# A change to a kernel

A Trainium2 kernel in raw Bass. Each change is traced through the code before it is run; then its result is given, and at the end why.

## The inputs

From the reference program:

~~~python
D_MODEL = 1024
BATCH = 1
SEQ = 256
DEPTH = 2
N_MEM = 256
HEAD_DIM = 64
N_MEM_HEADS = 4
MEM_WIDTH = N_MEM_HEADS * HEAD_DIM
CONV_WIDTH = D_MODEL - MEM_WIDTH
CONV_K = 3
N_Q_HEADS = CONV_WIDTH // HEAD_DIM
N_KV_HEADS = 4
GROUP = N_Q_HEADS // N_KV_HEADS
Q_WIDTH = N_Q_HEADS * HEAD_DIM
KV_WIDTH = N_KV_HEADS * HEAD_DIM
A_PROJ = 3 * CONV_WIDTH + MEM_WIDTH
B_PROJ = Q_WIDTH + MEM_WIDTH
WINDOW = 128
BLOCK = 128
REL_BUCKETS = 32
REL_MAX_DIST = 128
D_FF = ((8 * D_MODEL + 3 * 256 - 1) // (3 * 256)) * 256
N_A = DEPTH // 2
N_B = DEPTH - N_A
EPS = 1e-5
N_MIXERS = 2
N_ML_LAYERS = (DEPTH + 1) // 2
N_NSA_LAYERS = DEPTH // 2
RMS_EPS = 1e-6
LN_EPS = 1e-6
NEG_INF = -1e30
ML_INNER = 2 * D_MODEL
ML_HEADS = 4
ML_DH = ML_INNER // ML_HEADS
ML_CONV = 4
ML_QKV_BLK = 4
ML_NBLK = ML_INNER // ML_QKV_BLK
ML_CHUNK = 64
NSA_HEADS = 16
NSA_GROUPS = 4
NSA_HPG = NSA_HEADS // NSA_GROUPS
NSA_DK = 64
NSA_DV = 64
NSA_INNER = NSA_HEADS * NSA_DV
ROPE_DIM = NSA_DK // 4
def setup_inputs(seed=0):
    out = dict(first_inputs(seed))
    for name, value in second_inputs(seed + 1).items():
        if name != "x":
            out[name + "_2"] = value
    return out
def setup_inputs(seed=0):
    import zlib
    import numpy as np
    out = dict(_drawn_inputs(seed))
    spreads = {}
    factors = {'kv_norm': 3.934,
     'b_sinks': 6.75,
     'mem_norm': 7.967,
     'ml_conv_b_2': 3.077,
     'ml_ln_w_2': 5.395,
     'ml_skip_2': 8.0,
     'nsa_norm_2': 8.0,
     'nsa_b_gate_2': 8.0,
     'nsa_cmp_pe_2': 4.659,
     'final_norm_2': 2.957}
    for name, (base, spread) in spreads.items():
        noise = np.random.default_rng([zlib.crc32(name.encode()), seed]).standard_normal(out[name].shape)
        drawn = base * np.exp(spread * noise) if base else spread * noise
        out[name] = __import__('jax').numpy.asarray(drawn.astype(out[name].dtype))
    for name, factor in factors.items():
        out[name] = (out[name] * factor).astype(out[name].dtype)
    return out
~~~

## The kernel

This version passes the check below. Parts that the changes do not touch are left out, as marked.

~~~python
from contextlib import ExitStack
import numpy as np
import concourse.bass as bass
from concourse import mybir
F32 = mybir.dt.float32
F32R = mybir.dt.float32r
ALU = mybir.AluOpType
ACT = mybir.ActivationFunctionType
AX_X = mybir.AxisListType.X
P = 128
T = 256
D = 1024
KC = D // P
# ... lines 14 to 16 left out
FC = DFF // P
# ... lines 18 to 22 left out
ML_CH = 16
ML_SCALE = 512 ** -0.5
NCMP = 15
# ... lines 26 to 28 left out
COLS = {}
# ... lines 30 to 41 left out
def _plan(entries, banks):
    global _units
    out = {}
    for i, e in enumerate(entries):
        if e[0] == "out":
            out[e] = _units
            _units += 1
            continue
        bank = banks[len(out) % len(banks)] if isinstance(banks, list) else banks(e)
        last = [c.n for c in _chunks if c.bank == bank]
        c = Chunk(_units, len(_chunks), bank, last[-1] + 1 if last else 0)
# ... lines 53 to 58 left out
A_PRE = [("qm", 0), ("qm", 1)] + _trip(0) + [("K", 0, 0), ("K", 0, 1), ("V", 0)]
A_FILL = [_trip(1), [("K", 1, 0), ("K", 1, 1)], _trip(2), [("V", 1)], _trip(3), _trip(4), _trip(5)]
B_PRE = [("K", 0), ("K", 1), ("V", 0), ("q", 0), ("q", 1)]
# ... lines 62 to 74 stand in the diff
PA_OUT = _plan(OUT_ORDER, [])
PF0 = _plan(FFN_ORDER, _ffn_bank)
PB = _plan(B_PRE + _flat(B_FILL), [1, 3, 7])
PB_OUT = _plan(OUT_ORDER, [])
PF1 = _plan(FFN_ORDER, _ffn_bank)
# ... lines 80 to 82 left out
    kind, c = e
# ... lines 84 to 89 left out
PN = _plan(N_PRE, [5, 6, 7])
PN.update(_plan(_flat(N_FILL), [7]))
PN_OUT = _plan(OUT_ORDER, [])
UNITS = _units
Z_BEFORE = [(2, 4), (5, 7), (8, 10), (11, 14)]
Z_BEHIND = [(4, 5), (7, 8), (10, 11), (14, 14)]
TASKS = ([("mem", 0, i) for i in range(4)] + [("swa", 0, i) for i in range(12)]
# ... lines 97 to 102 stand in the diff
Y_FFN1 = Y_B + 8
Y_ML = Y_FFN1 + FC
Y_N = Y_ML + ML_CH
Y_OF_PAIR = [Y_A_SLOTS.index(6), Y_A_SLOTS.index(7)] + [Y_B + i for i in range(8)] + [Y_N + i for i in range(8)]
# ... lines 107 to 111 left out
def swa_head(i):
    c, par = i // 2, i % 2
    return 3 * (2 * (c // 3) + par) + c % 3
def nsa_head(i):
    c, par = i // 2, i % 2
    return 4 * (2 * (c // 4) + par) + c % 4
def build(nc, xT, memT, stream, cols_d, ident_d, causal_d, bias_d, swamask_d, rope_d, perm_d, sel_d, bd_d, wif_d,
          gatew_d, w1_d, w2_d, out):
    with ExitStack() as ctx:
# ... lines 121 to 125 left out
        def region(nbytes):
            at = top[0]
# ... lines 128 to 130 left out
        def place(name, at, shape, dt=F32):
            return nc.alloc_sbuf_tensor_at(name, shape, dt, offset=base + at)
        def own(name, shape, dt=F32):
            n = int(np.prod(shape[1:])) * 4
            return place(name, region(n), shape, dt)
# ... lines 136 to 140 left out
        hxa = place("hxa", hxa_at, [P, KC, 2, T], F32R)
# ... lines 142 to 144 left out
        R = own("R", [P, T])
        Rm = own("Rm", [P, T])
        std = own("std", [P, T])
        cols = own("cols", [P, NCOLS])
        ident = own("ident", [P, P])
        ones = own("ones", [P, P])
        causal = own("causal", [P, P])
        rope = own("rope", [P, 2, T])
        perm = own("perm", [P, P])
        sel4 = own("sel4", [4, 4, P])
        w2 = own("w2", [P, 2, HD])
        eps = own("eps", [P, 3])
        gain2 = own("gain2", [P, KC])
        rcol = own("rcol", [P, 2])
        nmax = own("nmax", [P, 2, 6])
        sums = own("sums", [P, 2, 6])
        coef = own("coef", [P, 2, 6])
        esink = own("esink", [P, 2, 2])
        gates = own("gates", [P, 2, 48])
        gcol = own("gcol", [P, 2, 4])
        vbar = own("vbar", [P, 2])
        gwh = own("gwh", [P, KC, 48], F32R)
        gwl = own("gwl", [P, KC, 48], F32R)
        A = region(16384)
        B = region(16384)
        C = region(17792)
        Dr = region(16384)
        E = region(16384)
        F = region(12 * 384 * 4)
        y = place("y", A, [P, 8, 2, T], F32R)
        hxb = place("hxb", C, [P, KC, 2, T], F32R)
        mem = place("mem", Dr + 8192, [P, KC, T])
        hxm = place("hxm", B, [P, KC, 2, T], F32R)
        gatew = place("gatew", E + 13824, [P, KC, 48])
# ... lines 179 to 192 left out
        prob = place("prob", C, [P, 3, 800])
        pT = place("pT", C + 9600, [P, 2, 1024])
        biasm = place("biasm", F, [P, 12, 384])
# ... lines 196 to 243 left out
        def col(name, i=0, n=1, rows=slice(0, P)):
            if name == "final1*ml":
                return gain2[:, i:i + 1]
            a = COLS[name][0] + i
            return cols[rows, a:a + n]
# ... lines 249 to 253 left out
        proj_taken = sem("proj_taken")
        consts_set = sem("consts_set")
        sq_summed, rt_ready, coef_ready, probs2_ready = (
            sem("sq_summed"), sem("rt_ready"), sem("coef_ready"), sem("probs2_ready"))
# ... lines 258 to 264 left out
        silu_ready, prod_ready, yhi_ready, y_ready = (
            sem("silu_ready"), sem("prod_ready"), sem("yhi_ready"), sem("y_ready"))
        bias_ready = sem("bias_ready")
        scores_ready, rowmax_ready, exp_ready, probs_ready, turned, pT_copied, pT2_copied, head_out = (
            sem("scores_ready"), sem("rowmax_ready"), sem("exp_ready"), sem("probs_ready"), sem("turned"),
# ... lines 270 to 286 left out
        dve_chain, act_chain = sem("dve_chain"), sem("act_chain")
# ... lines 288 to 298 left out
        class Chain:
            def __init__(self, eng, s):
                self.eng, self.sem, self.n, self.loop = eng, s, 0, 0
            def __call__(self, ins):
                ins.then_inc(self.sem, 1)
# ... lines 304 to 307 left out
        def _(sp):
# ... lines 309 to 315 left out
            sp.dma_start(mem[:], memT).then_inc(mem_landed, 16)
# ... lines 317 to 321 left out
            sp.dma_start(biasm[:], bias_d).then_inc(bias_landed, 16)
# ... lines 323 to 332 left out
        def _(pe):
# ... lines 334 to 339 left out
            def project_to(u, s, bank, free, hx, first=None):
                if free is not None:
                    pe.wait_ge(proj_taken, free)
# ... lines 343 to 351 left out
            def project_tokens(c, hx):
                if c.free:
                    pe.wait_ge(proj_taken, c.free)
# ... lines 355 to 370 left out
            def accumulate(u, s, yk, first, last):
                weights(u)
                for n in range(KC):
                    mm = three(ps[:, n // 2, n % 2 * T:n % 2 * T + T], s % RING, slice(n * P, n * P + P), y,
                               (slice(None), yk, 0), (slice(None), yk, 1), start=(first and n % 2 == 0), stop=last)
                    if last and n % 2 == 1 and n < KC - 1:
                        mm.then_inc(acc_done, 1)
                mm.then_inc(unit_done, 1)
# ... lines 379 to 382 left out
                mm.then_inc(sumsq_ready, 1)
            def turn_r(r, norm, bank):
                pe.wait_ge(rms_ready, norm + 1)
# ... lines 386 to 407 stand in the diff
                        project(plan[e], hxm if e[0] == "K" else hx)
            def scores(t):
                kind, layer, i = TASKS[t]
                c, par = i // 2, i % 2
                rows = slice(HD * par, HD * par + HD)
                if t >= 2:
                    pe.wait_ge(exp_ready, t - 1)
                pe.wait_ge(proj_taken, NEEDS[kind, layer, c])
                sa = ps[:, 2 * (t % 2), :]
                sb = ps[:, 2 * (t % 2) + 1, :]
                if kind == "mem":
                    qc = (6 + c) if layer == 1 else c
# ... lines 420 to 436 left out
                mm.then_inc(scores_ready, 1)
            def turn(t):
                kind, layer, i = TASKS[t]
                pe.wait_ge(probs_ready, t + 1)
                if kind == "nsa":
                    pe.wait_ge(probs2_ready, t - NSA[0] + 1)
                    pe.wait_ge(pT_copied, t)
                    if t > NSA[0]:
                        pe.wait_ge(pT2_copied, t - NSA[0])
                elif t >= 2:
                    pe.wait_ge(pT_copied, t - 1)
                pr = prob[:, t % 3, :]
# ... lines 449 to 463 left out
            def head(t):
                kind, layer, i = TASKS[t]
# ... lines 466 to 470 left out
                elif par == 0 and pair >= 1:
                    pe.wait_ge(y_ready, Y_OF_PAIR[pair - 1] + 1)
# ... lines 473 to 476 left out
                if kind == "mem":
                    if layer == 0:
                        pe.wait_ge(proj_taken, PA["V", 0].n + 1)
# ... lines 480 to 483 left out
                elif kind == "swa":
# ... lines 485 to 487 left out
                else:
                    pe.wait_ge(pT2_copied, t - NSA[0] + 1)
# ... lines 490 to 492 left out
                    pe.matmul(o1, vs[:, 1, gc], pt[:, T:T + P], start=False, stop=False)
                    pe.matmul(o, vw[:, 0, gc], pt[:, 512:512 + T], start=False, stop=False)
                    pe.matmul(o1, vw[:, 1, gc], pt[:, 512 + T:896], start=False, stop=False)
# ... lines 496 to 505 stand in the diff
                project(plan["up", 0], hxa)
                sumsq(0, norm)
                project(plan["g", 1], hxa)
                project(plan["up", 1], hxa)
                pe.wait_ge(y_ready, y0 + 1)
                accumulate(u0 + 4, u0 + 4, 0, True, False)
                with pe.Fori(0, (FC - 2) // 2) as i:
                    for j in range(2):
                        s = u0 + 5 + 3 * j
                        n = 4 * i + (n0 + 4 + 2 * j)
                        project_to(RING * i + s, s, 4 + 2 * j, n - 3, hxa)
                        project_to(RING * i + (s + 1), s + 1, 5 + 2 * j, n - 2, hxa)
                        pe.wait_ge(y_ready, 2 * i + (y0 + 2 + j))
                        accumulate(RING * i + (s + 2), s + 2, 1 - j, False, False)
                pe.wait_ge(y_ready, y0 + FC)
                last = u0 + 3 * FC - 1
                accumulate(last, last, (FC - 1) % 2, False, True)
            pe.wait_ge(consts_set, 1)
            for j, e in enumerate(A_PRE):
                if e[0] == "V":
                    project_tokens(PA[e], hxm)
                elif e[0] == "K":
                    project(PA[e], hxm, 8 if e == ("K", 0, 0) else None)
                else:
                    project(PA[e], hxa, 0 if j == 0 else None)
                if j == 1:
                    sumsq(0, 0)
                if e == ("K", 0, 0):
                    sumsq(2, 1)
# ... lines 535 to 543 stand in the diff
            sumsq(0, 3)
            turn_r(R, 3, 4)
# ... lines 546 to 554 stand in the diff
                if c >= 2:
                    pe.wait_ge(qk_copied, c - 1)
                pe.matmul(ps[:, c % 2, 0:T], bdqk[:, 0, c, :], xconv[:, c, :], start=True, stop=True)
# ... lines 558 to 577 left out
            for c in range(ML_CH + 2):
# ... lines 579 to 593 left out
                if c == 3:
                    pe.wait_ge(proj_taken, PM["z", Z_EARLY[1]].n + 1)
# ... lines 596 to 645 left out
            def ml_out(a, b):
                for c in range(a, b):
                    pe.wait_ge(y_ready, Y_ML + c + 1)
# ... lines 649 to 651 left out
            for h in range(ML_HEADS):
# ... lines 653 to 658 left out
                if h == ML_HEADS - 1:
                    pe.wait_ge(proj_taken, PM["z", Z_LATE - 1].n + 1)
# ... lines 661 to 663 left out
            def rope_turn(r, bank, at):
                e = (("ks", 0), ("ks", 1), ("kw", 0), ("kw", 1))[r] if r < 4 else ("q", r - 4)
                pe.wait_ge(proj_taken, PN[e].n + 1)
                if 2 <= r < 6:
                    pe.wait_ge(q_roped, r - 1)
                src = (ks[:, 0, :], ks[:, 1, :], kw[:, 0, :], kw[:, 1, :])[r] if r < 4 else nq[:, r - 4, :]
                pe.matmul(ps[:, bank, at:at + T], perm[:], src, start=True, stop=True).then_inc(q_turned, 1)
# ... lines 671 to 692 left out
            for j, e in enumerate(N_PRE):
# ... lines 694 to 708 left out
                if j == 9:
                    pe.wait_ge(gw_ready, 1)
                    pe.wait_ge(proj_taken, PN["vs",].n + 1)
                    for st in range(2):
                        tok = slice(st * P, st * P + P)
                        for k in range(KC):
                            o = ps[:, 4, 64 + st * 48:64 + st * 48 + 48]
                            pe.matmul(o, hxa[:, k, 0, tok], gwh[:, k, :], start=(k == 0), stop=False)
                            pe.matmul(o, hxa[:, k, 1, tok], gwh[:, k, :], start=False, stop=False)
                            mm = pe.matmul(o, hxa[:, k, 0, tok], gwl[:, k, :], start=False, stop=(k == KC - 1))
                    mm.then_inc(glog_done, 1)
                if j == 11:
                    rope_turn(4, 0, 0)
                    pe.wait_ge(glog_ready, 1)
                    compress_out(0)
            rope_turn(5, 3, 0)
# ... lines 725 to 732 stand in the diff
            link = Chain(act, act_chain)
            def split(v):
                if v >= RING:
                    act.wait_ge(unit_done, v - RING + 1)
                act.wait_ge(landed[v % RAW], 16 * (v // RAW + 1))
                act.activation(wh[:, v % RING, :], raw[:, v % RAW, :], ACT.Copy).then_inc(wh_ready, 1)
            def ahead(u):
                if u + AHEAD < UNITS:
                    split(u + AHEAD)
            def ahead_in_loop(i, s):
# ... lines 743 to 745 left out
                act.activation(wh[:, v % RING, :], raw[:, v % RAW, :], ACT.Copy).then_inc(wh_ready, 1)
            def ahead_of(c, e):
                ahead(c.u)
                if e[0] in ("V", "vs", "vw"):
                    ahead(c.u + 1)
            def squares(src, rnd=None):
                for p in range(4):
                    if rnd is not None:
# ... lines 754 to 756 left out
            def highs(src, hx, gain, rnd=None):
                for k in range(KC):
                    if rnd is not None and k % 2 == 0:
                        act.wait_ge(x_ready, 4 * rnd + k // 2 + 1)
                    act.activation(hx[:, k, 0, :], src[:, k, :], ACT.Copy, scale=col(gain, k)).then_inc(hi_ready, 1)
            def root(norm, e, bank=0):
# ... lines 763 to 769 stand in the diff
                    if i - DRAIN >= a and (i - DRAIN) % 2 == 1:
                        head_high(i - DRAIN)
                    if a <= i - 2 < b and TASKS[a][0] == "nsa":
                        normalise_window(i - 2)
                    if a <= i - 1 < b:
                        exps(i - 1)
                    for e in (fills[i - a - 1] if 1 <= i - a <= len(fills) else []):
                        if e[0] == "c":
                            high(t_y[:], e[1], e[1])
                        if e[0] == "z":
                            act.wait_ge(proj_taken, plan[e].n + 1)
                            act.activation(n_e[:, e[1] % 2, :], zs[:, e[1], :], ACT.Exp, scale=-1.0)\
# ... lines 782 to 787 stand in the diff
                if t >= 3:
                    act.wait_ge(turned, t - 2)
                b = t % 2
                sa = ps[:, 2 * b, :]
                sb = ps[:, 2 * b + 1, :]
                def one(dst, src, j):
                    return act.activation(prob[:, t % 3, dst], src, ACT.Exp, bias=nmax[:, b, j:j + 1],
                                          accum_out=sums[:, b, j:j + 1])
                for st in range(2):
                    if kind == "mem":
                        e = one(slice(st * T, st * T + T), sa[:, st * T:st * T + T], st)
                        continue
                    o = slice(st * P, st * P + P + st * P)
                    if kind == "swa":
                        one(o, sa[:, o], st)
                        e = act.activation(esink[:, b, st:st + 1], nmax[:, b, st:st + 1], ACT.Exp,
                                           bias=col("sinks", swa_head(i)))
                    else:
                        c = slice(384 + NCMP * st, 384 + NCMP * st + NCMP)
                        one(c, sa[:, c], st)
                        one(o, sa[:, o], 2 + st)
                        e = one(slice(416 + o.start, 416 + o.stop), sb[:, o], 4 + st)
                e.then_inc(exp_ready, 1)
            def normalise_window(t):
                act.wait_ge(coef_ready, t - NSA[0] + 1)
                for st in range(2):
                    pr = prob[:, t % 3, 416 + st * P:544 + 2 * st * P]
                    e = act.activation(pr, pr, ACT.Copy, scale=coef[:, t % 2, 4 + st:5 + st])
                e.then_inc(probs2_ready, 1)
            def copy_turned(t):
                kind, layer, i = TASKS[t]
                act.wait_ge(turned, t + 1)
                if t >= 2:
                    act.wait_ge(head_out, t - 1)
                n = 2 * T if kind == "mem" else 384
                if kind == "nsa":
                    act.activation(pT[0:NCMP, t % 2, 384:512], ps[0:NCMP, 4, 384:512], ACT.Copy)
                bank = 4 if kind == "nsa" else 4 + t % 2
                act.activation(pT[:, t % 2, 0:n], ps[:, bank, 0:n], ACT.Copy).then_inc(pT_copied, 1)
            def head_high(t):
                kind, layer, i = TASKS[t]
                c = i // 2 + (6 if kind == "mem" else 0)
                if kind == "nsa":
                    act.wait_ge(prod_ready, M_N + c + 1)
                    act.activation(y[:, c, 0, :], n_y[:], ACT.Copy).then_inc(yhi_ready, 1)
                else:
                    act.wait_ge(head_out, t + 1)
                    act.activation(y[:, c, 0, :], ps[:, 6, 0:T], ACT.Copy).then_inc(yhi_ready, 1)
            def silu(n):
                act.wait_ge(proj_taken, n + 1)
                act.activation(f_s[:], f_g[:], ACT.Silu).then_inc(silu_ready, 1)
            def high(src, slot, m):
                act.wait_ge(prod_ready, m + 1)
                act.activation(y[:, slot, 0, :], src, ACT.Copy).then_inc(yhi_ready, 1)
# ... lines 842 to 874 left out
            for j, e in enumerate(A_PRE):
                ahead_of(PA[e], e)
                if j == 1:
                    highs(mem, hxm, "mem_norm")
                    squares(mem)
                if e == ("c", 0):
# ... lines 881 to 889 stand in the diff
            for e in B_PRE[:2]:
                ahead_of(PB[e], e)
            root(3, 0)
# ... lines 893 to 901 stand in the diff
            squares(x, 3)
            for k in range(KC):
                e = act.activation(xsq2[:, k, :], x[:, k, :], ACT.Square, scale=col("final1", k))
# ... lines 905 to 907 left out
            for c in range(ML_CH + 2):
                if c < ML_CH:
                    ahead(PM["x", c].u)
                    if c == 2:
                        for z in Z_EARLY:
                            ahead(PM["z", z].u)
# ... lines 914 to 919 left out
                if c >= 2:
# ... lines 921 to 923 left out
                    act.activation(mkk[:, b, :], ps[:, b % 2, T:2 * T], ACT.Copy).then_inc(qk_copied, 1)
# ... lines 925 to 927 left out
                    act.activation(vTc[:, b % 2, :], ps[:, 2, 0:T], ACT.Copy).then_inc(vT_copied, 1)
                if c < ML_CH:
                    act.wait_ge(conv_ready, c + 1)
                    act.activation(xconv[:, c, :], cacc[:], ACT.Silu, bias=col("mlconvb", c)).then_inc(xconv_ready, 1)
# ... lines 932 to 935 left out
            act.activation(g_em[:], g_n[:], ACT.Exp, scale=-1.0).then_inc(g_em_ready, 1)
            def decays(h):
                act.wait_ge(m_e, h + 1)
                act.activation(h_em[:, h % 2, :], ps[:, 2, T:2 * T], ACT.Copy).then_inc(m_em, 1)
                act.activation(h_w[:, h % 2, 0:384], h_w[:, h % 2, 0:384], ACT.Exp).then_inc(m_w, 1)
# ... lines 941 to 943 left out
            def gate_silu(c):
                act.wait_ge(proj_taken, PM["z", Z_LATE - 1].n + 1)
# ... lines 946 to 975 left out
            highs(x, hxa, "nsa", 5)
            squares(x, 5)
            for j, e in enumerate(N_PRE):
                ahead_of(PN[e], e)
                if j == 0:
                    root(7, 1)
                if j in (8, 11):
                    kv = int(j == 11)
                    act.wait_ge(h1_sum, kv + 1)
                    act.activation(h1[:, kv, :], ps[:, 1 + kv, 0:4 * NCMP], ACT.Silu).then_inc(h1_ready, 1)
# ... lines 986 to 994 stand in the diff
        def _(dve):
            link = Chain(dve, dve_chain)
# ... lines 997 to 1000 left out
            def ahead(u):
                if u + AHEAD < UNITS:
                    low(u + AHEAD, u + AHEAD + 1)
            def ahead_in_loop(i, s):
                low(s + AHEAD, RING * i + (s + AHEAD + 1))
            def lows(src, hx, gain, stage, ks_=range(KC)):
# ... lines 1007 to 1011 left out
            def invert(norm, dst):
                dve.wait_ge(std_ready, norm + 1)
                dve.reciprocal(dst[:], std[:]).then_inc(rms_ready, 1)
                dve.wait_ge(rms_ready, norm + 1)
            def take_from(u, bank, dst, r, scale=None):
                dve.wait_ge(unit_done, u + 1)
                src = ps[:, bank, 0:T]
                if scale is None:
                    dve.tensor_tensor(dst, src, r[:], ALU.mult).then_inc(proj_taken, 1)
                else:
                    dve.scalar_tensor_tensor(out=dst, in0=src, scalar=scale, in1=r[:], op0=ALU.mult,
                                             op1=ALU.mult).then_inc(proj_taken, 1)
# ... lines 1024 to 1029 left out
            def take_tokens(c, dst):
# ... lines 1031 to 1034 left out
                mm.then_inc(proj_taken, 1)
# ... lines 1036 to 1038 left out
            def residual(rnd, u_last, after=None):
                for p in range(4):
# ... lines 1041 to 1044 left out
                    dve.tensor_tensor(x[:, 2 * p:2 * p + 2, :], x[:, 2 * p:2 * p + 2, :], ps[:, p, :], ALU.add)\
                        .then_inc(x_ready, 1)
                    if after is not None and p:
                        after(p - 1)
                if after is not None:
                    after(3)
            def low_part(src, slot, yi):
# ... lines 1052 to 1133 stand in the diff
                    dve.wait_ge(head_out, t - 1)
                dve.tensor_copy(pT[0:NCMP, t % 2, 896:1024], ps[0:NCMP, 5, 384:512])
                dve.tensor_copy(pT[:, t % 2, 512:896], ps[:, 5, 0:384]).then_inc(pT2_copied, 1)
            def gate_pair(t):
                c = TASKS[t][2] // 2
# ... lines 1139 to 1141 left out
            def head_low(t):
                kind, layer, i = TASKS[t]
                c = i // 2 + (6 if kind == "mem" else 0)
                low_part(n_y[:] if kind == "nsa" else ps[:, 6, 0:T], c, Y_OF_PAIR[t // 2])
            def ffn(plan, norm, si0, y0, rnd, u_last, gain, stage):
# ... lines 1147 to 1150 left out
                def up(u, n, par, si, yi):
                    take_from(u, 5 + 2 * par, f_u[:], R)
                    dve.wait_ge(proj_taken, n + 1)
# ... lines 1154 to 1185 left out
            dve.tensor_tensor(gain2[:], col("final1", 0, KC), col("ml", 0, KC), ALU.mult).then_inc(gain2_ready, 1)
# ... lines 1187 to 1189 left out
            def take_a(e):
# ... lines 1191 to 1202 left out
                dve.wait_ge(proj_taken, c.n + 1)
# ... lines 1204 to 1211 left out
            for j, e in enumerate(A_PRE):
                if e == ("K", 0, 0):
                    ahead(PA[e].u)
                    invert(1, Rm)
                    take_from(PA[e].u, PA[e].bank, mk[:, 0, 0, :], Rm)
                    continue
                ahead_of(PA[e], e)
                if e == ("V", 0):
                    take_rcol(0, 4)
                take_a(e)
                if j == 1:
                    lows(mem, hxm, "mem_norm", 1)
# ... lines 1224 to 1232 stand in the diff
            ahead(PB["K", 0].u)
            ahead(PB["K", 1].u)
            invert(3, R)
            for c in range(2):
                take_from(PB["K", c].u, PB["K", c].bank, kb[:, c, :], R)
            lows(x, hxa, "mix1", 4)
            take_rcol(1, 4)
            ahead_of(PB["V", 0], ("V",))
            take_tokens(PB["V", 0], vb)
            for c in range(2):
                ahead(PB["q", c].u)
# ... lines 1244 to 1252 stand in the diff
            def norm_x(gain):
                for k in range(KC):
                    e = dve.scalar_tensor_tensor(out=x[:, k, :], in0=x[:, k, :], scalar=col(gain, k), in1=R[:],
# ... lines 1256 to 1258 left out
            def centre(h):
                v = mvt[:, :, 512 * h:512 * h + 512]
                link(dve.tensor_reduce(vbar[:], v, AX_X, ALU.add))
                link(dve.tensor_scalar(vbar[:], vbar[:], -1.0 / 512, None, ALU.mult))
                for st in range(2):
                    e = dve.tensor_scalar(v[:, st, :], v[:, st, :], vbar[:, st:st + 1], None, ALU.add)
# ... lines 1265 to 1267 left out
            for c in range(ML_CH + 3):
                if c < ML_CH:
# ... lines 1270 to 1282 left out
                    dve.wait_ge(proj_taken, ch.n + 1)
# ... lines 1284 to 1345 left out
            def gated(a, b):
                for c in range(a, b):
                    if c < ML_CH:
                        dve.wait_ge(silu_ready, S_ML + c + 1)
                        if c >= 2:
                            dve.wait_ge(y_ready, Y_ML + c - 1)
# ... lines 1352 to 1404 left out
            def rotate(r, bank, at):
# ... lines 1406 to 1410 left out
                dve.tensor_tensor(dst, dst, rt[:], ALU.add).then_inc(q_roped, 1)
# ... lines 1412 to 1424 left out
            for j, e in enumerate(N_PRE):
# ... lines 1426 to 1440 left out
                if j < 4:
                    dve.wait_ge(proj_taken, c.n + 1)
# ... lines 1443 to 1457 left out
            for st in range(2):
                g0 = gates[:, st, :].rearrange("p (h r) -> p r h", r=3)[:, 0, :]
                e = dve.tensor_scalar(g0, g0, col("cmpany", st), None, ALU.mult)
            link(e)
            rotate(4, 0, 0)
            dve.wait_ge(cmp_sum, 1)
            dve.tensor_copy(kcmp[:].rearrange("p k c -> p (k c)"), ps[:, 4, 0:2 * NCMP]).then_inc(cmp_ready, 1)
            rotate(5, 3, 0)
            dve.wait_ge(cmp_sum, 2)
            dve.tensor_copy(vcmp[:].rearrange("p g d -> p (g d)"), ps[0:NCMP, 4, HD:5 * HD]).then_inc(cmp_ready, 1)
            def take_n(e):
                if e[0] == "q":
# ... lines 1470 to 1478 stand in the diff
        @block.gpsimd
        def _(pool):
            def sum_squares(n):
                for p in range(1, 4):
# ... lines 1483 to 1486 left out
                    e = nc.gpsimd.tensor_tensor(q[:, 0:2, :], q[:, 0:2, :], q[:, 2 * p:2 * p + 2, :], ALU.add)
# ... lines 1488 to 1491 left out
            nc.gpsimd.tensor_tensor(biasm[:], biasm[:], swamask[:].unsqueeze(1).to_broadcast([P, 12, 384]),
                                    ALU.add).then_inc(bias_ready, 1)
# ... lines 1494 to 1504 left out
                nc.gpsimd.affine_select(out=d, in_=d, compare_op=ALU.is_ge, fill=0.0, base=0,
                                        pattern=[[0, 2], [1, P]], channel_multiplier=-1).then_inc(m_mask, 1)
            pool.wait_ge(prod_ready, M_N)
# ... lines 1508 to 1528 stand in the diff
            sum_squares(8)
def stream_units(a):
    units = []
    def chunk(w, lo_or_cols):
        cols = np.arange(lo_or_cols, lo_or_cols + P) if np.isscalar(lo_or_cols) else lo_or_cols
        units.append(w[:, cols].reshape(KC, P, P).transpose(1, 0, 2).reshape(P, 1024))
    def tokens(w, lo):
        v = w[:, lo:lo + 256].reshape(2, 4, P, 256).transpose(0, 2, 1, 3).reshape(2, P, 1024)
# ... lines 1537 to 1572 left out
    for kind, c in PM:
# ... lines 1574 to 1583 left out
        elif e[0] in start:
# ... lines 1585 to 1591 left out
def lay_out(a):
    f = np.float32
    cols = np.zeros((P, NCOLS), f)
    def put(name, v):
        lo, hi = COLS[name]
        cols[:, lo:hi] = v
    def col(v):
        return np.asarray(v).reshape(-1, P).T
# ... lines 1600 to 1615 left out
    lo = COLS["bif"][0]
# ... lines 1617 to 1679 left out
~~~

## The check

Each version is built for the chip and then run in the instruction-level simulator with its race detector on. The run must end, and the outputs must be finite and agree with the reference within bounds. A version can fail by a data race, a semaphore race, a deadlock, NaN or inf, wrong values, a read of memory that it has not written, or a refusal by the build. The simulator fills memory that was never written with NaN and refuses most reads of bytes that still belong to an earlier tile. The race detector takes semaphore waits and drains, with what follows from them, as order. Queue order serves between TensorE's matmuls and transposes, except in the row-tile case below; on another engine it does not order a compute instruction's write after an earlier compute instruction's read, whatever the distance. It also counts as data races, when nothing orders them, two engines on one PSUM bank and 32-partition quadrant, reads included; two matmuls from different row tiles of one tiling mode into one bank and quadrant; and two Pool instructions in which different Q7 cores both read or both write the same 16 partitions, the cores being counted from each operand's start partition. A wait on an engine's compute instruction covers its earlier compute instructions. Most reads of SBUF or PSUM bytes last written under another tensor's name are refused, padding included.

## Change 1, to the kernel above

~~~diff
--- before.py
+++ after.py
@@ -62,13 +62,15 @@
 B_FILL = [[("q", i // 2 + 2)] if i % 2 == 1 else [] for i in range(12)]
 N_PRE = [("kc", 0), ("kc", 1), ("vc", 0), ("vc", 1), ("ks", 0), ("ks", 1), ("kw", 0), ("kw", 1), ("vs",), ("vw",),
          ("q", 0), ("q", 1)]
-N_FILL = [[e] for e in (("q", 2), ("z", 0), ("q", 3), ("z", 1), ("q", 4), ("z", 2), ("q", 5), ("z", 3), ("q", 6),
-                        ("z", 4), ("q", 7), ("z", 5), ("z", 6), ("z", 7))]
+N_FILL = [[e] if e else [] for e in (("q", 2), ("z", 0), ("q", 3), ("z", 1), ("q", 4), ("z", 2), ("q", 5), ("z", 3),
+                                     ("q", 6), ("z", 4), ("q", 7), None, ("z", 5), None, ("z", 6), ("z", 7))]
 FFN_ORDER = [("g", 0), ("up", 0)] + [e for k in range(FC) for e in (
     [("g", k + 1), ("up", k + 1)] if k + 1 < FC else []) + [("out", k)]]
 OUT_ORDER = [("out", k) for k in range(KC)]
 def _flat(fill):
     return [e for f in fill for e in f]
+def kind_at(fills, i):
+    return fills[i][0][:2] if 0 <= i < len(fills) and fills[i] else (None, None)
 def _ffn_bank(e):
     return 4 + 2 * (e[1] % 2) + (e[0] == "up")
 PA = _plan(A_PRE + _flat(A_FILL), [1, 3, 7])
@@ -97,6 +99,7 @@
          + [("mem", 1, i) for i in range(4)] + [("nsa", 0, i) for i in range(16)])
 MEM_A, SWA, MEM_B, NSA = (0, 4), (4, 16), (16, 20), (20, 36)
 DRAIN = 5
+OUT_FROM = {0: 7, 4: 17, 20: 17}
 Y_A_SLOTS = [0, 1, 2, 3, 6, 4, 5, 7]
 Y_FFN0 = 8
 Y_B = Y_FFN0 + FC
@@ -386,22 +389,36 @@
                 for st in range(2):
                     mm = pe.transpose(ps[:, bank, st:st + 1], r[0:1, st * P:st * P + P], ident[0:1, 0:1])
                 mm.then_inc(rrow_turned, 1)
-            def attend(a, b, plan, fills, hx):
+            def attend(a, b, plan, fills, hx, out_plan, y0, slots):
+                done = 0
                 for i in range(a, b + DRAIN):
                     if i < b:
                         scores(i)
-                    if TASKS[a][0] == "nsa" and 1 <= i - a <= len(fills) and fills[i - a - 1][0][0] == "q":
-                        rope_turn(4 + fills[i - a - 1][0][1], 7, T)
+                    kind, c = kind_at(fills, i - a - 1)
+                    if plan is PN and kind == "q":
+                        rope_turn(4 + c, 7, T)
                     if a <= i - 3 < b:
                         turn(i - 3)
                     if a <= i - 4 < b:
                         head(i - 4)
                     if i - a < len(fills):
                         fill(i - a, plan, fills, hx)
+                    if i - a >= OUT_FROM[a]:
+                        out_unit(done, out_plan, y0, slots, b, plan)
+                        done += 1
+                for k in range(done, KC):
+                    out_unit(k, out_plan, y0, slots, b, plan)
+            def out_unit(k, out_plan, y0, slots, b, plan):
+                if k == 0:
+                    pe.wait_ge(exp_ready, b)
+                    pe.wait_ge(proj_taken, max(c.n for c in plan.values()) + 1)
+                pe.wait_ge(y_ready, y0 + k + 1)
+                accumulate(out_plan["out", k], out_plan["out", k], slots[k], k == 0, k == KC - 1)
             def fill(i, plan, fills, hx):
                 for e in fills[i]:
-                    if plan is PN and i >= 1 and fills[i - 1][0][0] == "q":
-                        pe.wait_ge(rt_ready, fills[i - 1][0][1] - 1)
+                    kind, c = kind_at(fills, i - 1)
+                    if plan is PN and kind == "q":
+                        pe.wait_ge(rt_ready, c - 1)
                     if e[0] == "V":
                         project_tokens(plan[e], hxm)
                     else:
@@ -496,10 +513,6 @@
                     cmp_p = pt[0:NCMP, :].rearrange("p (s c) -> p s c", s=2)[:, :, 384:512]
                     mm = pe.matmul(o, vcmp[:, g, :], cmp_p, start=False, stop=True)
                 mm.then_inc(head_out, 1)
-            def out_project(plan, y0, slots):
-                for k in range(KC):
-                    pe.wait_ge(y_ready, y0 + k + 1)
-                    accumulate(plan["out", k], plan["out", k], slots[k], k == 0, k == KC - 1)
             def ffn(plan, norm, y0, hs):
                 u0, n0 = plan["g", 0].u, plan["g", 0].n
                 project(plan["g", 0], hxa, 8 * hs)
@@ -535,9 +548,7 @@
                 if e == ("K", 0, 1):
                     pe.wait_ge(consts_landed, 16 * 7)
                     turn_r(Rm, 1, 4)
-            attend(*MEM_A, PA, A_FILL, hxa)
-            pe.wait_ge(proj_taken, PF0["g", 0].n)
-            out_project(PA_OUT, 0, Y_A_SLOTS)
+            attend(*MEM_A, PA, A_FILL, hxa, PA_OUT, 0, Y_A_SLOTS)
             ffn(PF0, 2, Y_FFN0, 2)
             project(PB["K", 0], hxb, 24)
             project(PB["K", 1], hxb)
@@ -546,9 +557,7 @@
             project_tokens(PB["V", 0], hxb)
             project(PB["q", 0], hxa, 32)
             project(PB["q", 1], hxa)
-            attend(SWA[0], MEM_B[1], PB, B_FILL, hxa)
-            pe.wait_ge(proj_taken, PF1["g", 0].n)
-            out_project(PB_OUT, Y_B, range(KC))
+            attend(SWA[0], MEM_B[1], PB, B_FILL, hxa, PB_OUT, Y_B, range(KC))
             ffn(PF1, 4, Y_FFN1, 5)
             def qkv(c):
                 pe.wait_ge(xconv_ready, c + 1)
@@ -725,8 +734,7 @@
             compress_out(1)
             pe.wait_ge(cmp_ready, 2)
             pe.wait_ge(q_roped, 6)
-            attend(*NSA, PN, N_FILL, hxa)
-            out_project(PN_OUT, Y_N, range(KC))
+            attend(*NSA, PN, N_FILL, hxa, PN_OUT, Y_N, range(KC))
             sumsq(0, 8)
         @block.scalar
         def _(act):
@@ -763,7 +771,8 @@
                 act.wait_ge(sumsq_ready, norm + 1)
                 act.activation(std[:], ps[:, bank, 0:T], ACT.Sqrt, bias=eps[:, e:e + 1], scale=1.0 / D)\
                     .then_inc(std_ready, 1)
-            def attend(a, b, plan, fills):
+            def attend(a, b, plan, fills, out_plan):
+                done = 0
                 for i in range(a, b + DRAIN):
                     if a <= i - 4 < b:
                         copy_turned(i - 4)
@@ -782,6 +791,11 @@
                                 .then_inc(z_exp, 1)
                     for e in (fills[i - a] if i - a < len(fills) else []):
                         ahead_of(plan[e], e)
+                    if i - a >= OUT_FROM[a]:
+                        ahead(out_plan["out", done])
+                        done += 1
+                for k in range(done, KC):
+                    ahead(out_plan["out", k])
             def exps(t):
                 kind, layer, i = TASKS[t]
                 act.wait_ge(rowmax_ready, t + 1)
@@ -881,9 +895,7 @@
                     high(t_y[:], 0, 0)
                 if e == ("K", 0, 0):
                     root(1, 0, bank=2)
-            attend(*MEM_A, PA, A_FILL)
-            for k in range(KC):
-                ahead(PA_OUT["out", k])
+            attend(*MEM_A, PA, A_FILL, PA_OUT)
             ffn(PF0, 2, M_FFN0, 0, "ffn0")
             highs(x, hxb, "kv", 1)
             squares(x, 1)
@@ -893,9 +905,7 @@
             highs(x, hxa, "mix1")
             for e in B_PRE[2:]:
                 ahead_of(PB[e], e)
-            attend(SWA[0], MEM_B[1], PB, B_FILL)
-            for k in range(KC):
-                ahead(PB_OUT["out", k])
+            attend(SWA[0], MEM_B[1], PB, B_FILL, PB_OUT)
             ffn(PF1, 4, M_FFN1, 2, "ffn1")
             act.wait_ge(gain2_ready, 1)
             highs(x, hxa, "final1*ml", 3)
@@ -986,9 +996,7 @@
                 if j == 10:
                     act.wait_ge(glog_ready, 1)
                     act.activation(gates[:], gates[:], ACT.Exp, scale=-1.0).then_inc(gexp_ready, 1)
-            attend(*NSA, PN, N_FILL)
-            for k in range(KC):
-                ahead(PN_OUT["out", k])
+            attend(*NSA, PN, N_FILL, PN_OUT)
             squares(x, 6)
             root(8, 1)
         @block.vector
@@ -1052,82 +1060,109 @@
                 dve.wait_ge(yhi_ready, yi + 1)
                 dve.tensor_tensor(y[:, slot, 1, :], src, y[:, slot, 0, :].bitcast(F32), ALU.subtract)\
                     .then_inc(y_ready, 1)
-            def attend(a, b, plan, fills, take_fill):
+            def attend(a, b, plan, fills, take_fill, out_plan):
                 nsa = TASKS[a][0] == "nsa"
+                taken = 0
                 for i in range(a, b + DRAIN):
                     done = i - DRAIN if i - DRAIN >= a and (i - DRAIN) % 2 == 1 else None
                     if done is not None and nsa:
                         gate_pair(done)
                     if a <= i - 4 < b and nsa:
                         copy_window(i - 4)
-                    if a <= i - 2 < b:
-                        normalise(i - 2)
                     if done is not None:
                         head_low(done)
-                    if nsa and 2 <= i - a <= len(fills) + 1 and fills[i - a - 2][0][0] == "z":
-                        c = fills[i - a - 2][0][1]
+                    kind, c = kind_at(fills, i - a - 2)
+                    if nsa and kind == "z":
                         dve.wait_ge(z_den, c + 1)
                         dve.reciprocal(n_e[:, c % 2, :], n_e[:, c % 2, :]).then_inc(z_inv, 1)
                     last = fills[i - a - 1] if 1 <= i - a <= len(fills) else []
                     for e in last:
                         take_fill(e)
-                    if i < b:
-                        rowmax(i)
-                    if nsa and last and last[0][0] == "q":
-                        c = last[0][1]
+                    maxima_and_probs(i if i < b else None, i - 2 if a <= i - 2 < b else None)
+                    kind, c = kind_at(fills, i - a - 1)
+                    if nsa and kind == "q":
                         dve.wait_ge(q_turned, 5 + c)
                         dve.wait_ge(q_roped, 4 + c)
                         dve.tensor_tensor(rt[:], ps[:, 7, T:2 * T], rope[:, 1, :], ALU.mult).then_inc(rt_ready, 1)
                     for e in (fills[i - a] if i - a < len(fills) else []):
                         ahead_of(plan[e], e)
-            def rowmax(t):
-                kind, layer, i = TASKS[t]
-                b = t % 2
-                dve.wait_ge(scores_ready, t + 1)
-                nm = nmax[:, b, :]
-                if kind == "mem":
+                    if i - a >= OUT_FROM[a]:
+                        ahead(out_plan["out", taken])
+                        taken += 1
+                for k in range(taken, KC):
+                    ahead(out_plan["out", k])
+            def maxima_and_probs(t, u):
+                at = {}
+                def mark(name, ins):
+                    ins.then_inc(dve_chain, 1)
+                    link.n += 1
+                    at[name] = link.n
+                def need(name):
+                    dve.wait_ge(dve_chain, at[name])
+                kt = TASKS[t][0] if t is not None else None
+                ku, _, iu = TASKS[u] if u is not None else (None, 0, 0)
+                if kt:
+                    b = t % 2
+                    nm = nmax[:, b, :]
+                    dve.wait_ge(scores_ready, t + 1)
+                if ku:
+                    v = u % 2
+                    n = 6 if ku == "nsa" else 2
+                if kt == "mem":
                     dve.tensor_reduce(nm[:, 0:2], ps[:, 2 * b, :].rearrange("p (s m) -> p s m", s=2), AX_X, ALU.max,
                                       negate=True).then_inc(rowmax_ready, 1)
-                elif kind == "swa":
-                    h = swa_head(i)
+                elif kt == "swa":
+                    ht = swa_head(TASKS[t][2])
                     sa = ps[:, 2 * b, 0:384]
-                    link(dve.tensor_tensor(sa, sa, biasm[:, h, :], ALU.add))
-                    dve.tensor_reduce(nm[:, 0:1], sa[:, 0:P], AX_X, ALU.max)
-                    link(dve.tensor_reduce(nm[:, 1:2], sa[:, P:384], AX_X, ALU.max))
-                    dve.tensor_scalar(nm[:, 0:2], nm[:, 0:2], col("sinks", h), -1.0, ALU.max, ALU.mult)\
-                        .then_inc(rowmax_ready, 1)
-                else:
+                    mark("biased", dve.tensor_tensor(sa, sa, biasm[:, ht, :], ALU.add))
+                elif kt == "nsa":
                     both = ps[:, 2 * b:2 * b + 2, :]
                     diag = both.rearrange("p a (i c) -> p a i c", c=T)[:, :, :, 0:P]
                     dve.tensor_tensor(diag, diag, causal[:].unsqueeze(1).unsqueeze(1).to_broadcast([P, 2, 2, P]),
                                       ALU.add)
                     cm = ps[:, 2 * b, 384:384 + 2 * NCMP]
-                    link(dve.tensor_tensor(cm, cm, col("cmpmask", 0, 2 * NCMP), ALU.add))
+                    mark("biased", dve.tensor_tensor(cm, cm, col("cmpmask", 0, 2 * NCMP), ALU.add))
+                if ku:
+                    dve.wait_ge(exp_ready, u + 1)
+                if ku == "swa":
+                    mark("sums", dve.tensor_tensor(sums[:, v, 0:2], sums[:, v, 0:2], esink[:, v, :], ALU.add))
+                elif ku:
+                    mark("coef", dve.reciprocal(coef[:, v, 0:n], sums[:, v, 0:n]))
+                if kt == "swa":
+                    need("biased")
+                    dve.tensor_reduce(nm[:, 0:1], sa[:, 0:P], AX_X, ALU.max)
+                    mark("max", dve.tensor_reduce(nm[:, 1:2], sa[:, P:384], AX_X, ALU.max))
+                elif kt == "nsa":
+                    need("biased")
                     branches = nm[:, 2:6].rearrange("p (a s) -> p a s", s=2)
                     dve.tensor_reduce(branches[:, :, 0], both[:, :, 0:P], AX_X, ALU.max, negate=True)
                     dve.tensor_reduce(nm[:, 0:2], cm.rearrange("p (s c) -> p s c", s=2), AX_X, ALU.max, negate=True)
                     dve.tensor_reduce(branches[:, :, 1], both[:, :, P:384], AX_X, ALU.max, negate=True)\
                         .then_inc(rowmax_ready, 1)
-            def normalise(t):
-                kind, layer, i = TASKS[t]
-                b = t % 2
-                dve.wait_ge(exp_ready, t + 1)
-                n = 6 if kind == "nsa" else 2
-                if kind == "swa":
-                    link(dve.tensor_tensor(sums[:, b, 0:2], sums[:, b, 0:2], esink[:, b, :], ALU.add))
-                link(dve.reciprocal(coef[:, b, 0:n], sums[:, b, 0:n]))
-                if kind == "nsa":
-                    h = nsa_head(i)
-                    cf = coef[:, b, :].rearrange("p (r s) -> p r s", s=2)
+                if ku == "swa":
+                    need("sums")
+                    mark("coef", dve.reciprocal(coef[:, v, 0:n], sums[:, v, 0:n]))
+                elif ku == "nsa":
+                    h = nsa_head(iu)
+                    cf = coef[:, v, :].rearrange("p (r s) -> p r s", s=2)
+                    need("coef")
                     dve.tensor_tensor(cf, cf, gates[:, :, 3 * h:3 * h + 3].rearrange("p s r -> p r s"),
                                       ALU.mult).then_inc(coef_ready, 1)
-                    dve.wait_ge(coef_ready, t - NSA[0] + 1)
-                parts = ([(0, T), (T, 2 * T)] if kind == "mem" else [(0, P), (P, 384)] if kind == "swa" else
-                         [(384, 399), (399, 414), (0, P), (P, 384)])
-                for j, (lo, hi) in enumerate(parts):
-                    pr = prob[:, t % 3, lo:hi]
-                    mm = dve.tensor_scalar(pr, pr, coef[:, b, j:j + 1], None, ALU.mult)
-                mm.then_inc(probs_ready, 1)
+                if kt == "swa":
+                    need("max")
+                    dve.tensor_scalar(nm[:, 0:2], nm[:, 0:2], col("sinks", ht), -1.0, ALU.max, ALU.mult)\
+                        .then_inc(rowmax_ready, 1)
+                if ku == "nsa":
+                    dve.wait_ge(coef_ready, u - NSA[0] + 1)
+                elif ku:
+                    need("coef")
+                if ku:
+                    parts = ([(0, T), (T, 2 * T)] if ku == "mem" else [(0, P), (P, 384)] if ku == "swa" else
+                             [(384, 399), (399, 414), (0, P), (P, 384)])
+                    for j, (lo, hi) in enumerate(parts):
+                        pr = prob[:, u % 3, lo:hi]
+                        mm = dve.tensor_scalar(pr, pr, coef[:, v, j:j + 1], None, ALU.mult)
+                    mm.then_inc(probs_ready, 1)
             def copy_window(t):
                 dve.wait_ge(turned, t + 1)
                 if t - NSA[0] >= 2:
@@ -1224,9 +1259,7 @@
             dve.wait_ge(consts_landed, 16 * 7)
             link(dve.tensor_copy(gwh[:], gatew[:]))
             dve.tensor_tensor(gwl[:], gatew[:], gwh[:].bitcast(F32), ALU.subtract).then_inc(gw_ready, 1)
-            attend(*MEM_A, PA, A_FILL, take_a)
-            for k in range(KC):
-                ahead(PA_OUT["out", k])
+            attend(*MEM_A, PA, A_FILL, take_a, PA_OUT)
             ffn(PF0, 2, S_FFN0, Y_FFN0, 0, PA_OUT["out", 7], "ffn0", 2)
             residual(1, PF0["out", FC - 1], lambda p: lows(x, hxb, "kv", 3, (2 * p, 2 * p + 1)))
             dve.wait_ge(bias_ready, 1)
@@ -1244,9 +1277,7 @@
                 take(PB["q", c], qm[:, c, :], R, scale=SCALE)
             def take_b(e):
                 take(PB[e], qm[:, e[1], :], R, scale=SCALE)
-            attend(SWA[0], MEM_B[1], PB, B_FILL, take_b)
-            for k in range(KC):
-                ahead(PB_OUT["out", k])
+            attend(SWA[0], MEM_B[1], PB, B_FILL, take_b, PB_OUT)
             ffn(PF1, 4, S_FFN1, Y_FFN1, 2, PB_OUT["out", 7], "ffn1", 5)
             dve.wait_ge(gain2_ready, 1)
             residual(3, PF1["out", FC - 1], lambda p: lows(x, hxa, "final1*ml", 6, (2 * p, 2 * p + 1)))
@@ -1470,9 +1501,7 @@
                     take(PN[e], nq[:, e[1], :], R, scale=SCALE)
                 else:
                     take(PN[e], zs[:, e[1], :], R)
-            attend(*NSA, PN, N_FILL, take_n)
-            for k in range(KC):
-                ahead(PN_OUT["out", k])
+            attend(*NSA, PN, N_FILL, take_n, PN_OUT)
             residual(5, UNITS - 1)
             invert(8, R)
             norm_x("final2")
@@ -1508,21 +1537,19 @@
             pool.dma_start(w1[:], w1_d).then_inc(w1_landed, 16)
             sum_squares(7)
             for i in range(len(N_FILL) + 1):
-                if i >= 1 and N_FILL[i - 1][0][0] == "z":
-                    c = N_FILL[i - 1][0][1]
+                kind, c = kind_at(N_FILL, i - 1)
+                if kind == "z":
                     pool.wait_ge(z_inv, c + 1)
                     nc.gpsimd.tensor_tensor(zs[:, c, :], zs[:, c, :], n_e[:, c % 2, :], ALU.mult).then_inc(z_silu, 1)
-                if i == len(N_FILL):
-                    continue
-                e = N_FILL[i][0]
-                if e[0] == "q":
+                kind, c = e = kind_at(N_FILL, i)
+                if kind == "q":
                     pool.wait_ge(proj_taken, PN[e].n + 1)
                     nc.gpsimd.tensor_tensor(nqr[:, e[1], :], nq[:, e[1], :], rope[:, 0, :], ALU.mult)\
                         .then_inc(q_cos, 1)
                     pool.wait_ge(q_cos, e[1] - 1)
                     pool.wait_ge(rt_ready, e[1] - 1)
                     nc.gpsimd.tensor_tensor(nqr[:, e[1], :], nqr[:, e[1], :], rt[:], ALU.add).then_inc(q_roped, 1)
-                else:
+                elif kind == "z":
                     pool.wait_ge(z_exp, e[1] + 1)
                     n = n_e[:, e[1] % 2, :]
                     nc.gpsimd.tensor_scalar(n, n, 1.0, None, ALU.add).then_inc(z_den, 1)
~~~

### Trace

1. The hunks, in order.
- `N_FILL` gains two empty slots (index 11 and 13); `kind_at` is a safe lookup.
- `OUT_FROM = {0: 7, 4: 17, 20: 17}` sets the relative trip where output units start.
- PE `attend` interleaves `out_unit` (PSUM banks 0 to 3, `y`, `exp_ready`, `proj_taken`, `y_ready`). `out_project` and the waits before it go. `fill` uses `kind_at` before its `rt_ready` wait.
- ACT and DVE `attend` call `ahead` for output units inside the loop.
- DVE `rowmax` and `normalise` merge into `maxima_and_probs(t, u)`, placed after `take_fill`. It touches `nmax`, `sums`, `coef`, `prob`, score banks and `dve_chain`.
- Pool walks `N_FILL` through `kind_at`.

2. Do the empty slots break the plan? `_flat` of an empty list adds nothing, so the unit order stays q2, z0, ..., q7, z5, z6, z7. `kind_at` unpacks two items. The first entries of `A_FILL`, `B_FILL` and `N_FILL` slots have at least two fields as far as printed: `("K", 1, 0)[:2]`, `("V", 1)`, `("q", 2)`. `_trip` is left out, but its entries are used with `e[1]`. Pool's `e` is `(None, None)` on an empty slot and neither branch runs. Closed.

3. Bank 7 after q7. `rope_turn(11, 7, T)` is issued on relative trip 11 and DVE reads `ps[:, 7, T:2 * T]` on its trip 11. Slot 11 is empty, and z5 at slot 12 sees `kind_at(fills, 11)` as None, so its `rt_ready` wait is gone. Can z5's matmul meet that DVE read? On PE trip 12, `head(8)` comes before the fill and has `pe.wait_ge(pT2_copied, t - NSA[0] + 1)`, which is 9. DVE raises that in `copy_window` on its trip 12, after the trip 11 read of bank 7. A wait on an engine's compute instruction covers its earlier compute instructions, so this closes.

4. z pipeline. z6 and z7 sit in slots 14 and 15. DVE inverts them on trips 16 and 17, and the pairs 6 and 7 are gated on trips 18 and 20. z5 is inverted on trip 14 and gated on 16. `n_e` alternates on c%2; z7 reuses z5's slot, whose silu Pool issues at index 13. ACT's only wait there is on `proj_taken`; the waits in `gate_pair` are left out. Nothing printed circles.

5. Output accumulation in banks 0 to 3. Unit 0 waits `exp_ready >= b`, so every score was read: DVE reads come before `rowmax_ready`, and ACT's before `exp_ready`. `proj_taken` at the plan's largest n plus 1 clears fills in banks 1, 3, 7. Turns use banks 4 and 5, heads bank 6. Closed.

6. Deadlock by output units? MEM_A: trips 0 to 8, units 0 and 1 at trips 7 and 8. The last fill, `_trip(5)` at slot 6, is taken by DVE on trip 7 before any output `ahead`. y order is conv 0, 1, 2, 3, pair 6, conv 4, 5, pair 7, as `Y_A_SLOTS` says, because `head_low` still precedes `take_fill`. SWA and NSA: unit k at trip 17+k needs pair k, ready on DVE trip 2k+6, for k=3 trip 12. ACT's `split` waits `unit_done` for v - RING + 1, an earlier unit if AHEAD is below RING; those constants are left out. No cycle appears.

7. Moving the probabilities of task i-2 behind `scores_ready(i)`: PE `scores(i)` wants `exp_ready` i-1, given by ACT on trip i-1. `turn(i-3)` wants probabilities from DVE trip i-1. No cycle.

8. SWA order inside `maxima_and_probs`. "biased", then wait `exp_ready`, then "sums", maxima, "coef", then the `tensor_scalar` with `rowmax_ready`. The Trainium skill says the DRAIN does not make a same-engine read-after-write safe; `need("biased")`, `need("sums")`, `need("max")` and `need("coef")` supply those waits. `link.n` advances with each mark. How `Chain` uses `loop` is left out, so nothing is claimed about it. Both reads of `sums[:, v]` precede the `rowmax_ready` increment.

9. NSA order. `reciprocal(coef, sums)` is issued before the last maximum carrying `rowmax_ready`, so the read of `sums` is covered. The `coef` write waits `exp_ready` u+1, which comes after ACT's `normalise_window(u-2)`. Closed.

10. MEM order. With t = 2, u = 0: b = 0, v = 0. DVE issues `tensor_reduce(nm[:, 0:2], ...)` with `.then_inc(rowmax_ready, 1)`, bringing it to 3. Only then comes `dve.wait_ge(exp_ready, u + 1)` (value 1) and `mark("coef", dve.reciprocal(coef[:, v, 0:n], sums[:, v, 0:n]))`, reading `sums[:, 0, 0:2]`.
ACT's `exps(2)` waits `rowmax_ready` >= 3 and writes `accum_out=sums[:, b, j:j + 1]` with b = 0, the same bytes. Is anything else in the way?

11. Search for another order before ACT `exps(2)`, on ACT trip 3.
- `if t >= 3: act.wait_ge(turned, t - 2)` does not apply at t = 2.
- `copy_turned` needs i - 4 >= 0 and `head_high` needs i - 5 >= 0, so neither runs on trip 3. `normalise_window` is NSA only.
- ACT trip 2 handles fill slot 1, the two K entries, with no `high`. Its `ahead_of` for slot 2 waits `landed` and `unit_done`. PE's slot 2 units need `proj_taken` for the three chunks before them in the bank rotation, all taken by DVE before `maxima_and_probs(2, 0)`. Low weights for any unit so awaited come at least RING units earlier than the unit being handled, hence from DVE `ahead` calls before this read.
The wait on `rowmax_ready` covers instructions up to the reduction, not the reciprocal behind it. The removed order ran `normalise(i - 2)` before `rowmax(i)`, and that covered the read.

12. The same holds for t = 3, u = 1: `turned` >= 1 is task 0, whose probabilities DVE made on trip 2, before trip 3's read. Later mem tasks in MEM_B repeat the shape. The physical overlap would need a quick ACT, but between ACT and DVE the detector takes only waits and drains as order.

13. Weighing: banks, fills and output units close. The first fault met is in the first attention group, task 2: ACT's accumulator write to `sums[:, 0]` against DVE's reciprocal read of it, ordered by nothing. A stall or wrong value has no printed support. The forecast is a data race on `sums`.

Verdict before the run: it fails with a data race (chance of passing: 6 in 100).

### Result

The version failed with a data race.

~~~text
RaceCondition: Single-core race (core 0)
WRITE(sums_71) without proper synchronization with prior op READ(sums_71) which is DVE instruction #75, but this WRITE is only synchronized with DVE instructions through #74.
Prior Instruction I-7500 : DVE Reciprocal wait:S[exp_ready]>=1 out=[dt.float32@coef_72_set:[[12, 128], [1, 2]]] in=[dt.float32@sums_71_set:[[12, 128], [1, 2]]]  update:S[dve_chain]++1
Current Instruction I-5971 : ACT Activation wait:S[rowmax_ready]>=3 out=[dt.float32@prob_98_set+1600:[[2400, 128], [1, 256]], dt.float32@sums_71_set:[[12, 128], [1, 1]]] in=[dt.float32@ps_set:[[4096, 128], [1, 256]], dt.float32@nmax_70_set:[[12, 128], [1, 1]], 1, 0] func=ActivationFunctionType.Exp 
~~~

## Trying a fix

Steps 10 and 11 found this: the message's READ is the `coef_72` reciprocal, DVE #75; ACT's `rowmax_ready` >= 3 reaches only #74. Tasks 16 and 17 repeat it behind "swa" sums. Issuing the "mem" reduction after both reciprocal branches covers all these reads.

~~~diff
--- before.py
+++ after.py
@@ -1109,8 +1109,5 @@
                     v = u % 2
                     n = 6 if ku == "nsa" else 2
-                if kt == "mem":
-                    dve.tensor_reduce(nm[:, 0:2], ps[:, 2 * b, :].rearrange("p (s m) -> p s m", s=2), AX_X, ALU.max,
-                                      negate=True).then_inc(rowmax_ready, 1)
-                elif kt == "swa":
+                if kt == "swa":
                     ht = swa_head(TASKS[t][2])
                     sa = ps[:, 2 * b, 0:384]
@@ -1149,5 +1146,8 @@
                     dve.tensor_tensor(cf, cf, gates[:, :, 3 * h:3 * h + 3].rearrange("p s r -> p r s"),
                                       ALU.mult).then_inc(coef_ready, 1)
-                if kt == "swa":
+                if kt == "mem":
+                    dve.tensor_reduce(nm[:, 0:2], ps[:, 2 * b, :].rearrange("p (s m) -> p s m", s=2), AX_X, ALU.max,
+                                      negate=True).then_inc(rowmax_ready, 1)
+                elif kt == "swa":
                     need("max")
                     dve.tensor_scalar(nm[:, 0:2], nm[:, 0:2], col("sinks", ht), -1.0, ALU.max, ALU.mult)\
~~~

Every read of `sums` by task u now precedes the `rowmax_ready` increment of task u + 2, also where a "mem" task follows "swa". The new wait order asks `exp_ready` u + 1 before that increment; ACT gives it a trip earlier, so no circle appears. Reuse of `coef` is covered by `need` on the trip between. The later output units and left-out lines remain the main risk of a second fault. Chance of passing: 77 in 100.

The patched version passed the check.

The pass bears out the cause and shows no second fault behind it in the simulator; the patched version was not run on a chip. It cures the fault, since the reads now come before the signal itself. Given up is the mem maximum's place ahead of the `exp_ready` wait; the swa and nsa interleaving stays. The moved line serves tasks 16 and 17 too, which no run tested alone.

## Why change 1 failed

By the check's text, a wait on an engine's compute instruction covers that instruction and the engine's compute instructions before it; the message shows that by itself it does not reach a later one.

On a chip nothing orders the pair either, and the Trainium skill's architecture page calls unsynced access a real hazard. The short reciprocal probably reads before the 256-element activation delivers its sum, so actual damage is unclear (not run).

The trace in hindsight. Step 10 decided the case and step 11 was right that the `turned` wait starts at t = 3. Step 8's line that both reads of `sums[:, v]` come first holds where task t is itself swa; at t = 16, u = 14 the failing version signalled before both.

Step 11's `proj_taken` and RING arguments rest on left-out lines; the message settles them for this pair. Step 6 also leaned on left-out RING and AHEAD; the pass of the patched version shows no deadlock in the simulator from the output units.

To carry over. When two routines on one queue are interleaved, check for each branch which reads and writes now fall behind the increment that lets another engine overwrite the buffer, and whether another wait still orders them. Here swa and nsa kept the `sums` read ahead of `rowmax_ready`, and only the mem branch did not.
